# A change to a kernel

A Trainium2 kernel in raw Bass. Each change is traced through the code before it is run; then its result is given, and at the end why.

## The inputs

From the reference program:

~~~python
D_MODEL = 1024
BATCH = 1
SEQ = 2048
DEPTH = 2
GRID_W = 64
CTX_LEN = 256
HEAD_DIM = 64
N_Q_HEADS = 12
N_KV_HEADS = 4
Q_PER_KV = N_Q_HEADS // N_KV_HEADS
ATTN_W = N_Q_HEADS * HEAD_DIM
KV_W = N_KV_HEADS * HEAD_DIM
ROPE_THETA = 10000.0
ROPE_PAIRS = HEAD_DIM // 4
Q_BLOCK = 128
N_FGROUPS = 4
FGROUP_W = 64
FNET_W = N_FGROUPS * FGROUP_W
EVEN_MIX_W = ATTN_W + FNET_W
EVEN_IN_W = 2 * ATTN_W + 2 * KV_W + 2 * FNET_W
EVEN_SPLITS = [ATTN_W, 2 * ATTN_W, 2 * ATTN_W + KV_W, 2 * ATTN_W + 2 * KV_W, 2 * ATTN_W + 2 * KV_W + FNET_W]
MLSTM_HEADS = 4
MLSTM_HEAD_DIM = 256
MLSTM_W = MLSTM_HEADS * MLSTM_HEAD_DIM
CHUNK = 128
N_GATES = 4 * MLSTM_HEADS
ODD_IN_W = 5 * MLSTM_W + N_GATES
ODD_SPLITS = [MLSTM_W, 2 * MLSTM_W, 3 * MLSTM_W, 4 * MLSTM_W, 5 * MLSTM_W]
N_EVEN = (DEPTH + 1) // 2
N_ODD = DEPTH // 2
ALPHA = (2.0 * DEPTH) ** 0.25
BETA = (8.0 * DEPTH) ** -0.25
EPS = 1e-6
kernel_name = 'hybrid_gqa_fnet_mlstm_prefix_dit'
_drawn_inputs = setup_inputs
def setup_inputs(seed: int = 0) -> dict:
    key = jax.random.key(seed)
    ks = jax.random.split(key, 17)
    nrm = lambda k, shape, std: jax.random.normal(k, shape, jnp.float32) * std
    lin = jnp.linspace(3.0, 6.0, MLSTM_HEADS, dtype=jnp.float32)
    zer = jnp.zeros((MLSTM_HEADS,), jnp.float32)
    gate_base = jnp.concatenate([zer, lin, zer, lin])
    return {
        'x': nrm(ks[0], (BATCH, SEQ, D_MODEL), 1.0),
        'c': nrm(ks[1], (BATCH, D_MODEL), 1.0),
        'ctx': nrm(ks[2], (BATCH, CTX_LEN, D_MODEL), 1.0),
        'c_ctx': nrm(ks[3], (D_MODEL,), 1.0),
        'ada_w': nrm(ks[4], (DEPTH, D_MODEL, 3 * D_MODEL), 0.5 * D_MODEL ** -0.5),
        'ada_b': nrm(ks[5], (DEPTH, 3 * D_MODEL), 0.02),
        'post_ln_gain': 1.0 + nrm(ks[6], (DEPTH, D_MODEL), 0.02),
        'post_ln_bias': nrm(ks[7], (DEPTH, D_MODEL), 0.02),
        'even_w_in': nrm(ks[8], (N_EVEN, D_MODEL, EVEN_IN_W), D_MODEL ** -0.5),
        'even_q_gain': 1.0 + nrm(ks[9], (N_EVEN, HEAD_DIM), 0.02),
        'even_k_gain': 1.0 + nrm(ks[10], (N_EVEN, HEAD_DIM), 0.02),
        'even_f_gain': 1.0 + nrm(ks[11], (N_EVEN, N_FGROUPS, FGROUP_W), 0.02),
        'even_w_fmix': nrm(ks[12], (N_EVEN, N_FGROUPS, FGROUP_W, FGROUP_W), FGROUP_W ** -0.5),
        'even_w_out': nrm(ks[13], (N_EVEN, EVEN_MIX_W, D_MODEL), BETA * EVEN_MIX_W ** -0.5),
        'odd_w_in': nrm(ks[14], (N_ODD, D_MODEL, ODD_IN_W), D_MODEL ** -0.5),
        'odd_gate_bias': gate_base + nrm(ks[15], (N_ODD, N_GATES), 0.1),
        'odd_w_out': nrm(ks[16], (N_ODD, MLSTM_W, D_MODEL), BETA * MLSTM_W ** -0.5),
    }
def setup_inputs(seed=0):
    import zlib
    import numpy as np
    out = dict(_drawn_inputs(seed))
    spreads = {}
    factors = {'even_q_gain': 8.0, 'even_k_gain': 8.0, 'even_f_gain': 21.807}
    for name, (base, spread) in spreads.items():
        noise = np.random.default_rng([zlib.crc32(name.encode()), seed]).standard_normal(out[name].shape)
        drawn = base * np.exp(spread * noise) if base else spread * noise
        out[name] = __import__('jax').numpy.asarray(drawn.astype(out[name].dtype))
    for name, factor in factors.items():
        out[name] = (out[name] * factor).astype(out[name].dtype)
    return out
~~~

## The kernel

This version passes the check below. Parts that the changes do not touch are left out, as marked.

~~~python
from contextlib import ExitStack
import numpy as np
import concourse.bass as bass
from concourse import mybir
F32 = mybir.dt.float32
F32R = mybir.dt.float32r
ALU = mybir.AluOpType
ACT = mybir.ActivationFunctionType
AX = mybir.AxisListType
P = 128
D = 1024
KD = D // P
# ... lines 13 to 18 left out
HD = 64
# ... lines 20 to 29 left out
C_QK, C_V, C_U, C_GATE = 0, QW + KVW, QW + 2 * KVW, QW + 2 * KVW + FW
# ... lines 31 to 34 left out
class Memory:
    def __init__(self, nc):
        self.nc, self.stack, self.all, self.sems = nc, ExitStack(), ExitStack(), []
    def sb(self, name, shape, dt=F32):
        return self.stack.enter_context(self.nc.sbuf_tensor(name, shape, dt))
    def ps(self, name, shape=(P, 512)):
        return self.stack.enter_context(self.nc.psum_tensor(name, list(shape), F32))
    def sem(self, name, count=None):
        new = [self.nc.alloc_semaphore(name if count is None else f"{name}{i}") for i in range(count or 1)]
        self.sems += new
        return new[0] if count is None else new
# ... lines 46 to 56 left out
class Steps:
    def __init__(self, eng, sem, base=0):
        self.eng, self.sem, self.base, self.n = eng, sem, base, 0
    def did(self, ins):
        ins.then_inc(self.sem, 1)
# ... lines 62 to 64 left out
def modulation(nc, m, a, s, keep):
    ct = m.sb("mod_c", [P, KD, 2])
    sil = m.sb("mod_silu", [P, KD, 2])
    sil_row = m.sb("mod_silu_row", [P, 2, KD, P])
    wbuf = m.sb("mod_w", [P, 2, KD, CH])
# ... lines 70 to 85 left out
        if n % NCH < 4:
            n_col += 1
            used.append((col_mm, n_col))
        else:
            n_row += 2 if n < NCH else 1
            used.append((row_mm, n_row))
    PER_LAYER = 6
    with nc.Block() as block:
        @block.sync
        def _(sp):
            sp.dma_start(ct[:], a["c_cols"]).then_inc(small, 16)
            sp.dma_start(bcol[:], a["ada_b_cols"]).then_inc(small, 16)
            for l in range(2):
                sp.dma_start(brow[:, l, :], a["ada_b"][l:l + 1, 2 * D:3 * D].broadcast_to([P, D])).then_inc(small, 16)
            for n in range(2 * NCH):
                l, c = n // NCH, n % NCH
                if n >= 2:
                    sp.wait_ge(*used[n - 2])
                sp.dma_start(wbuf[:, n % 2], a["ada_w"][l, :, c * CH:(c + 1) * CH].rearrange("(k p) n -> p k n", p=P)).then_inc(w_ld[n % 2], 16)
        @block.scalar
        def _(act):
            act.wait_ge(small, 64)
            nc.scalar.activation(sil[:], ct[:], ACT.Silu).then_inc(silu_done, 1)
            for n, (l, src, h) in enumerate(rows):
                act.wait_ge(row_done, n + 1)
                act.dma_start(s["gates"][l * 2 + src, :, h * CH:(h + 1) * CH], gate[:, n, :]).then_inc(st, 16)
            act.wait_ge(st, 16 * len(rows))
        @block.vector
        def _(dve):
            dve.wait_ge(silu_done, 1)
            for src in range(2):
                nc.vector.tensor_copy(sil_row[:, src], sil[:, :, src:src + 1].broadcast_to([P, KD, P])).then_inc(rows_done, 1)
            nr = 0
            for l in range(2):
                dve.wait_ge(*used[l * NCH + 3])
                nc.vector.tensor_tensor(cols[:, l], pcol[:, 0:32].rearrange("p (t s) -> p t s", s=2),
                                        bcol[:, l, :].unsqueeze(2).broadcast_to([P, 16, 2]), ALU.add).then_inc(col_done, 1)
                dve.wait_ge(col_done, PER_LAYER * l + 1)
                nc.vector.tensor_scalar(cols[:, l, 8:16], cols[:, l, 8:16], 1.0, None, ALU.add).then_inc(col_done, 1)
                dve.wait_ge(col_done, PER_LAYER * l + 2)
                for which in range(2):
                    v = cols[:, l, 8 * which:8 * which + 8, :]
                    nc.vector.tensor_copy(keep["mod"][:, l, which, CT:NT, :], v[:, :, 0].unsqueeze(1).broadcast_to([P, LT, KD])).then_inc(col_done, 1)
                    nc.vector.tensor_copy(keep["mod"][:, l, which, 0:CT, :], v[:, :, 1].unsqueeze(1).broadcast_to([P, CT, KD])).then_inc(col_done, 1)
                for h in range(2):
                    for src in range(2 - l):
                        dve.wait_ge(row_mm, nr + 1)
                        nc.vector.tensor_tensor(gate[:, nr, :], prow[nr % 2][:], brow[:, l, h * CH:(h + 1) * CH], ALU.add).then_inc(row_done, 1)
                        nr += 1
        @block.tensor
        def _(pe):
            pe.wait_ge(rows_done, 2)
            nr = 0
            for n in range(2 * NCH):
                l, c = n // NCH, n % NCH
                pe.wait_ge(w_ld[n % 2], 16 * (n // 2 + 1))
                if c < 4:
                    if l == 1 and c == 0:
                        pe.wait_ge(col_done, 1)
                    for j in range(4):
                        t = 4 * c + j
                        for k in range(KD):
                            mm = nc.tensor.matmul(pcol[:, 2 * t:2 * t + 2], wbuf[:, n % 2, k, j * P:(j + 1) * P], sil[:, k, :],
                                                  start=(k == 0), stop=(k == KD - 1))
                    mm.then_inc(col_mm, 1)
                else:
                    for src in range(2 - l):
                        if nr >= 2:
                            pe.wait_ge(row_done, nr - 1)
                        for k in range(KD):
                            mm = nc.tensor.matmul(prow[nr % 2][:], sil_row[:, src, k, :], wbuf[:, n % 2, k, :], start=(k == 0), stop=(k == KD - 1))
                        mm.then_inc(row_mm, 1)
                        nr += 1
    m.end()
def normalised(nc, m, layer, x_src, mod, h_hi, h_lo, first, count, ident):
    tag = f"ln{layer}{first}_"
    x = m.sb(tag + "x", [P, 2, D])
    xn = m.sb(tag + "xn", [P, 2, D])
    hf = m.sb(tag + "h", [P, 2, KD, P])
    stats = m.sb(tag + "stats", [P, 2, 2, 6])
# ... lines 166 to 172 stand in the diff
    tr_done, hf_done = m.sem(tag + "tr", 2), m.sem(tag + "hf", 2)
    hi_done, lo_done, ready = m.sem(tag + "hi", 2), m.sem(tag + "lo", 2), m.sem(tag + "ready")
    with nc.Block() as block:
        @block.sync
        def _(sp):
            with sp.Fori(0, count // 2) as v:
                for p in range(2):
                    sp.wait_ge(x_used[p], v)
                    sp.dma_start(x[:, p, :], x_src[bass.ds((2 * v + p + first) * P, P), :]).then_inc(x_ld[p], 16)
        @block.vector
        def _(dve):
            def statistics(n, p, v):
                dve.wait_ge(x_ld[p], 16 * v + 16)
                for h in range(2):
# ... lines 187 to 193 stand in the diff
                dve.wait_ge(rstd_done, n + 1)
                dve.wait_ge(tr_done[p], v)
                nc.vector.tensor_scalar(xn[:, p, :], x[:, p, :], mv[:, p, 0:1], rstd[:, p, :], ALU.subtract, ALU.mult).then_inc(x_used[p], 1)
            def modulate(n, p, v):
# ... lines 198 to 204 stand in the diff
            def body(n, p, v):
                statistics(n + 1, 1 - p, v + p)
                modulate(n, p, v)
                normalise(n + 1, 1 - p, v + p)
            statistics(0, 0, 0)
            normalise(0, 0, 0)
            with dve.Fori(0, count // 2 - 1) as v:
                for p in range(2):
                    body(2 * v + p, p, v)
            body(count - 2, 0, count // 2 - 1)
            modulate(count - 1, 1, count // 2 - 1)
        @block.gpsimd
        def _(pool):
# ... lines 218 to 237 stand in the diff
            with pe.Fori(0, count // 2) as v:
# ... lines 239 to 244 stand in the diff
def split_mm(nc, out, s_hi, s_lo, m_hi, m_lo, start, stop):
    nc.tensor.matmul(out, s_hi, m_hi, start=start, stop=False)
    nc.tensor.matmul(out, s_hi, m_lo, start=False, stop=False)
    return nc.tensor.matmul(out, s_lo, m_hi, start=False, stop=stop)
def projected(nc, m, tag, w_src, out, h_hi, h_lo, wbuf, chunks, first, tiles, gates=None):
    wst, whi, wlo = wbuf
    nt = len(tiles)
    NS = nt // 2
    stage = m.sb(tag + "stage", [P, NS, CH])
    acc = [m.ps(tag + f"acc{i}") for i in range(NS)]
    w_ld, hi_done, lo_done = m.sem(tag + "w_ld"), m.sem(tag + "w_hi"), m.sem(tag + "w_lo")
    used = m.sem(tag + "w_used", 2)
    mm_done, out_done, stored = m.sem(tag + "mm", NS), m.sem(tag + "out", NS), m.sem(tag + "stored", NS)
    c0, nch = chunks[0], len(chunks)
    if gates is not None:
        wg, wg_hi, wg_lo, graw, gbias, wg_src, gbias_src = gates
        gacc = [m.ps(tag + f"gacc{i}") for i in range(2)]
        g_ld, g_split, g_mm, g_out = m.sem(tag + "g_ld"), m.sem(tag + "g_split"), m.sem(tag + "g_mm"), m.sem(tag + "g_out")
        spans = [(t0, min(4, nt - t0)) for t0 in range(0, nt, 4)]
    def over_chunks(eng, body):
        with eng.Fori(0, nch // 2) as v:
            for p in range(2):
                body(2 * v + p, v, p)
        if nch % 2:
            body(nch - 1, nch // 2, 0)
    with nc.Block() as block:
        @block.sync
        def _(sp):
            def store(c, v, p):
                for j in range(nt):
                    q = j % NS
                    sp.wait_ge(out_done[q], 2 * c + j // NS + 1)
                    sp.dma_start(out[(first + tiles[j]) * P:(first + tiles[j] + 1) * P, bass.ds((c + c0) * CH, CH)], stage[:, q, :]).then_inc(stored[q], 16)
            over_chunks(sp, store)
            for q in range(NS):
                sp.wait_ge(stored[q], 16 * 2 * nch)
        @block.scalar
        def _(act):
            if gates is not None:
                act.dma_start(wg[:], wg_src).then_inc(g_ld, 16)
                act.dma_start(gbias[:], gbias_src).then_inc(g_ld, 16)
            def load(c, v, p):
                act.wait_ge(lo_done, c)
                act.dma_start(wst[:], w_src[:, bass.ds((c + c0) * CH, CH)].rearrange("(k p) n -> p k n", p=P)).then_inc(w_ld, 16)
                act.wait_ge(w_ld, 16 * c + 16)
                act.wait_ge(used[p], v)
                nc.scalar.activation(whi[:, p], wst[:], ACT.Copy).then_inc(hi_done, 1)
            over_chunks(act, load)
        @block.gpsimd
        def _(pool):
            def split(c, v, p):
                pool.wait_ge(w_ld, 16 * c + 16)
                pool.wait_ge(hi_done, c + 1)
                nc.gpsimd.tensor_tensor(wlo[:, p], wst[:], whi[:, p].bitcast(F32), ALU.subtract).then_inc(lo_done, 1)
            over_chunks(pool, split)
        @block.vector
        def _(dve):
            if gates is not None:
                dve.wait_ge(g_ld, 32)
                nc.vector.tensor_copy(wg_hi[:], wg[:]).then_inc(g_split, 1)
                dve.wait_ge(g_split, 1)
                nc.vector.tensor_tensor(wg_lo[:], wg[:], wg_hi[:].bitcast(F32), ALU.subtract).then_inc(g_split, 1)
                for i, (t0, n) in enumerate(spans):
                    dve.wait_ge(g_mm, i + 1)
                    nc.vector.tensor_scalar(graw[:, (first + t0) * P:(first + t0 + n) * P], gacc[i % 2][:, 0:n * P], gbias[:], None, ALU.add).then_inc(g_out, 1)
            def out_of_psum(c, v, p):
                for j in range(nt):
                    q = j % NS
                    if j < nt - 1:
                        dve.wait_ge(mm_done[q], (2 if q < NS - 1 else 1) * c + j // NS + 1)
                    else:
                        dve.wait_ge(used[p], v + 1)
                    dve.wait_ge(stored[q], 16 * (2 * c + j // NS))
                    nc.vector.tensor_copy(stage[:, q, :], acc[q][:]).then_inc(out_done[q], 1)
            over_chunks(dve, out_of_psum)
        @block.tensor
        def _(pe):
            if gates is not None:
                pe.wait_ge(g_split, 2)
                for i, (t0, n) in enumerate(spans):
                    if i >= 2:
                        pe.wait_ge(g_out, i - 1)
                    for k in range(KD):
                        mm = split_mm(nc, gacc[i % 2][:, 0:n * P], wg_hi[:, k, :], wg_lo[:, k, :],
                                      h_hi[:, k, t0:t0 + n, :].rearrange("p t n -> p (t n)"), h_lo[:, k, t0:t0 + n, :].rearrange("p t n -> p (t n)"),
                                      k == 0, k == KD - 1)
                    mm.then_inc(g_mm, 1)
            def products(c, v, p):
                pe.wait_ge(lo_done, c + 1)
                for j in range(nt):
                    q = j % NS
                    pe.wait_ge(out_done[q], 2 * c + j // NS)
                    for k in range(KD):
                        mm = split_mm(nc, acc[q][:], h_hi[:, k, tiles[j], :], h_lo[:, k, tiles[j], :], whi[:, p, k, :], wlo[:, p, k, :], k == 0, k == KD - 1)
                    mm.then_inc(mm_done[q] if j < nt - 1 else used[p], 1)
            over_chunks(pe, products)
def projections(nc, m, a, s, keep, layer, graw):
    ncols = (W0_COLS, W1_COLS)[layer]
    x_src, w_src, out = ((a["x"], a["w0"], s["proj0"]), (s["x1"], a["w1"], s["proj1"]))[layer]
    for part, (first, count) in enumerate(PARTS):
        tag = f"pj{layer}{part}_"
        h_hi = m.sb(tag + "h_hi", [P, KD, count, P], F32R)
        h_lo = m.sb(tag + "h_lo", [P, KD, count, P], F32R)
        outer, m.stack = m.stack, ExitStack()
        normalised(nc, m, layer, x_src, keep["mod"], h_hi, h_lo, first, count, keep["ident"])
        m.end()
        wbuf = (m.sb(tag + "wst", [P, KD, CH]), m.sb(tag + "whi", [P, 2, KD, CH], F32R), m.sb(tag + "wlo", [P, 2, KD, CH], F32R))
        if layer == 0:
            projected(nc, m, tag, w_src, out, h_hi, h_lo, wbuf, range(ncols // CH), first, range(count))
        else:
            gates = (m.sb(tag + "wg", [P, KD, P]), m.sb(tag + "wg_hi", [P, KD, P], F32R), m.sb(tag + "wg_lo", [P, KD, P], F32R), graw,
                     m.sb(tag + "gbias", [P, 1]), a["w_gate"].rearrange("(k p) n -> p k n", p=P), a["gate_bias"])
            if part == 0:
                with_weights, m.stack = m.stack, ExitStack()
                projected(nc, m, tag, w_src, out, h_hi, h_lo, wbuf, range(0, 4), first, range(count), gates)
                m.free()
                m.stack = with_weights
                projected(nc, m, tag + "b", w_src, out, h_hi, h_lo, wbuf, range(4, 10), first, range(CT, count))
            else:
                projected(nc, m, tag, w_src, out, h_hi, h_lo, wbuf, range(0, 10), first, range(count), gates)
# ... lines 365 to 370 left out
def heads(nc, m, a, s, keep, kres, vres):
# ... lines 372 to 381 left out
    half, eps = m.sb("hd_half", [P, C_GATE // HD]), m.sb("hd_eps", [P, C_GATE // HD])
# ... lines 383 to 386 left out
    NGR = (NQ + 2 * NKV) // 4
    tp = [m.ps(f"hd_tp{i}") for i in range(NGR)]
    const, ld = m.sem("hd_const"), m.sem("hd_ld", 2)
    raw_used = m.sem("hd_raw_used", 2)
    sq_done, ss_done, rs_done, ready = m.sem("hd_sq_done"), m.sem("hd_ss_done"), m.sem("hd_rs_done"), m.sem("hd_ready")
    chain, nrm_done, un_done, prod_done, rot_done = (m.sem("hd_" + x) for x in ("chain", "nrm_done", "un_done", "prod_done", "rot_done"))
    hi_done, lo_done = m.sem("hd_hi_done"), m.sem("hd_lo_done")
    tr_done, tr_out, stored, un_stored = m.sem("hd_tr", NGR), m.sem("hd_tr_out", NGR), m.sem("hd_stored", 2), m.sem("hd_un_stored", 2)
    ident = keep["ident"]
    bq = C_QK + D
    with nc.Block() as block:
        @block.sync
        def _(sp):
            sp.dma_start(gq[:], a["qk_gain"].broadcast_to([P, D])).then_inc(const, 16)
            sp.dma_start(gf[:], a["f_gain"].broadcast_to([P, FW])).then_inc(const, 16)
            with sp.Fori(0, NT // 2) as v:
# ... lines 403 to 408 left out
        def _(act):
            with act.Fori(0, NT // 2) as v:
                for p in range(2):
# ... lines 412 to 415 left out
                    for g in range(NGR):
                        act.wait_ge(tr_done[g], n)
                    nc.scalar.activation(vres[:, n, :, 0:HD], raw[:, p, C_V:C_U].rearrange("p (h d) -> p h d", d=HD), ACT.Copy).then_inc(hi_done, 1)
                    act.wait_ge(rot_done, n + 1)
                    nc.scalar.activation(parts[:, 0:NHD, 0:HD], rot[:, p], ACT.Copy).then_inc(hi_done, 1)
                    nc.scalar.activation(parts[:, NQ:NHD, HD:P], rot[:, p, NQ:NHD, :], ACT.Copy).then_inc(hi_done, 1)
                    for g in (0, 2, 4):
                        act.wait_ge(tr_done[g], n + 1)
                        if g == 0:
                            act.wait_ge(stored[p], 16 * v)
                        src = tp[g][:].rearrange("p (h n) -> p h n", n=P)
# ... lines 427 to 437 left out
        def _(pool):
            nc.gpsimd.memset(half[:], -0.5).then_inc(ready, 1)
            nc.gpsimd.memset(eps[:], HD * EPS).then_inc(ready, 1)
            pool.wait_ge(ready, 2)
            with pool.Fori(0, NT // 2) as v:
                for p in range(2):
                    n = 2 * v + p
                    pool.wait_ge(ss_done, n + 1)
                    nc.gpsimd.tensor_tensor(rs[:], ss[:], eps[:], ALU.add).then_inc(ready, 1)
                    pool.wait_ge(ready, n + 3)
                    nc.gpsimd.tensor_tensor(rs[:], rs[:], half[:], ALU.pow).then_inc(rs_done, 1)
# ... lines 449 to 453 left out
        def _(dve):
# ... lines 455 to 458 left out
            with dve.Fori(0, NT // 2) as v:
                for p in range(2):
# ... lines 461 to 464 left out
                    nc.vector.tensor_reduce(ss[:], sq[:].rearrange("p (h d) -> p h d", d=HD), AX.X, ALU.add).then_inc(ss_done, 1)
# ... lines 466 to 479 left out
                    c.did(nc.vector.tensor_tensor(rot[:, p, :, 0:32], prod[:, 0], prod[:, 2], ALU.subtract))
                    nc.vector.tensor_tensor(rot[:, p, :, 32:64], prod[:, 1], prod[:, 3], ALU.add).then_inc(rot_done, 1)
                    assert c.n == K
                    dve.wait_ge(hi_done, 3 * n + 1)
                    nc.vector.tensor_tensor(vres[:, n, :, HD:P], raw[:, p, C_V:C_U].rearrange("p (h d) -> p h d", d=HD), vres[:, n, :, 0:HD].bitcast(F32), ALU.subtract).then_inc(raw_used[p], 1)
                    dve.wait_ge(hi_done, 3 * n + 3)
                    dve.wait_ge(rot_done, n + 1)
                    nc.vector.tensor_tensor(parts[:, 0:NQ, HD:P], rot[:, p, 0:NQ, :], parts[:, 0:NQ, 0:HD].bitcast(F32), ALU.subtract).then_inc(lo_done, 1)
                    for i in range(2):
                        nc.vector.tensor_tensor(parts[:, NHD:, i * HD:(i + 1) * HD], rot[:, p, NQ:NHD, :], parts[:, NQ:NHD, 0:HD].bitcast(F32), ALU.subtract).then_inc(lo_done, 1)
                    for g in (1, 3):
                        dve.wait_ge(tr_done[g], n + 1)
                        src = tp[g][:].rearrange("p (h n) -> p h n", n=P)
# ... lines 493 to 495 left out
        def _(pe):
            with pe.Fori(0, NT // 2) as v:
                for p in range(2):
                    n = 2 * v + p
                    pe.wait_ge(lo_done, 3 * n + 3)
                    for g in range(NGR):
                        pe.wait_ge(tr_out[g], n)
                        for i in range(4):
                            tr = nc.tensor.transpose(tp[g][:, i * P:(i + 1) * P], parts[:, 4 * g + i, :].bitcast(F32), ident[:])
                        tr.then_inc(tr_done[g], 1)
def attention(nc, m, a, s, keep, kres, vres, tag, q0, nq, nk):
# ... lines 507 to 523 left out
    tp = [m.ps(tag + f"tp{i}") for i in range(2)]
    acc = m.ps(tag + "acc")
    fold_ld, v_done = m.sem(tag + "fold_ld"), m.sem(tag + "v")
    q_ld, s_done, mx_done, bias_done = m.sem(tag + "q_ld", 2), m.sem(tag + "s"), m.sem(tag + "mx"), m.sem(tag + "bias")
    e_done, t_done, hi_done, lo_done = m.sem(tag + "e"), m.sem(tag + "t"), m.sem(tag + "hi"), m.sem(tag + "lo")
    pv_done, r_done, ot_done, fold_done = m.sem(tag + "pv"), m.sem(tag + "r"), m.sem(tag + "ot"), m.sem(tag + "fold")
    o_done, stored = m.sem(tag + "o"), m.sem(tag + "stored", 2)
    scale = HD ** -0.5
# ... lines 532 to 534 left out
    def over_heads(eng, before, body, after):
        with eng.Fori(0, NKV) as g:
# ... lines 537 to 540 left out
            if V > 2:
                with eng.Fori(1, V - 1) as v:
# ... lines 543 to 551 left out
    with nc.Block() as block:
# ... lines 553 to 577 left out
        def _(act):
            def hi(g, i, p, v, b):
# ... lines 580 to 582 left out
                nc.scalar.activation(e_hi[:, t0:t0 + w, p, :], tp[(p * G + b) % 2][:, 0:w * P].rearrange("p (t n) -> p t n", n=P), ACT.Copy).then_inc(hi_done, 1)
# ... lines 584 to 586 left out
            def body(g, i, p, v):
                act.wait_ge(bias_done, g * M + i + 1)
                for b, (t0, w) in enumerate(groups):
# ... lines 590 to 592 left out
                    nc.scalar.activation(e[:, p, t0 * P:(t0 + w) * P], sc[b][:, 0:w * P], ACT.Exp, bias=nbias[:, p:p + 1], scale=scale,
# ... lines 594 to 601 left out
        def _(dve):
# ... lines 603 to 606 left out
            def bias(g, i, p):
# ... lines 608 to 611 left out
                nc.vector.tensor_scalar(nbias[:, p:p + 1], mx[:, G:G + 1], -scale, None, ALU.mult).then_inc(bias_done, 1)
            def lo(g, i, p, b):
                t0, w = groups[b]
                dve.wait_ge(hi_done, (g * M + i) * G + b + 1)
                nc.vector.tensor_tensor(e_lo[:, t0:t0 + w, p, :], tp[(p * G + b) % 2][:, 0:w * P].rearrange("p (t n) -> p t n", n=P), e_hi[:, t0:t0 + w, p, :].bitcast(F32), ALU.subtract).then_inc(lo_done, 1)
# ... lines 617 to 628 left out
            def before(g):
# ... lines 630 to 632 left out
                bias(g, 0, 0)
            def body(g, i, p, v):
                for b in range(G):
                    if not is_last(i):
                        maximum(g, i + 1, b)
                        if b == G - 1:
                            bias(g, i + 1, 1 - p)
# ... lines 640 to 645 left out
        def _(pe):
# ... lines 647 to 655 left out
            def turned(g, i, p, b):
                t0, w = groups[b]
                pe.wait_ge(e_done, (g * M + i) * G + b + 1)
                wait(pe, lo_done, (g * M + i) * G - 1, b if not (fixed(i) and i * G + b < 2) else 0)
                for t in range(w):
                    mm = nc.tensor.transpose(tp[(p * G + b) % 2][:, t * P:(t + 1) * P], e[:, p, (t0 + t) * P:(t0 + t + 1) * P], keep["ident"][:])
                mm.then_inc(t_done, 1)
            def values(g, v, b):
                t0, w = groups[b]
                pe.wait_ge(lo_done, (g * M + 2 * v + 1) * G + b + 1)
# ... lines 666 to 696 left out
def fourier(nc, m, a, s, keep):
# ... lines 698 to 707 left out
    pg, py, po = m.ps("fo_pg"), [m.ps(f"fo_py{i}") for i in range(2)], [m.ps(f"fo_po{i}") for i in range(2)]
# ... lines 709 to 712 left out
    with nc.Block() as block:
# ... lines 714 to 727 left out
        def _(dve):
            dve.wait_ge(ld, 80)
            c = Steps(dve, chain)
            c.did(nc.vector.tensor_tensor(z[:, H + 1, 0, :], u[:, 0], u[:, 1], ALU.add))
            c.did(nc.vector.tensor_tensor(z[:, H + 2, 0, :], u[:, 0], u[:, 1], ALU.subtract))
            x = u[:, CT:]
            c.did(nc.vector.tensor_tensor(ev[:], x[:, 1:H], x[:, LT - 1:H:-1], ALU.add))
            c.did(nc.vector.tensor_tensor(od[:], x[:, 1:H], x[:, LT - 1:H:-1], ALU.subtract))
            for r in range(H + 1):
                c.did(nc.vector.tensor_tensor(z[:, r, 0, :], x[:, 0], x[:, H], ALU.add if r % 2 == 0 else ALU.subtract))
            c.did(nc.vector.memset(z[:, 0:H + 1:H, 1:3, :], 0.0))
            for i in range(1, H):
                c.wait()
                for r in range(H + 1):
                    co = float(np.cos(2 * np.pi * ((i * r) % LT) / LT))
                    c.did(nc.vector.scalar_tensor_tensor(z[:, r, 0, :], ev[:, i - 1], co, z[:, r, 0, :], ALU.mult, ALU.add))
                for r in range(1, H):
# ... lines 745 to 747 left out
                    else:
                        c.did(nc.vector.scalar_tensor_tensor(z[:, r, 1, :], od[:, i - 1], si, z[:, r, 1, :], ALU.mult, ALU.add))
# ... lines 750 to 802 left out
def mixer_out(nc, m, a, s, keep, layer, out):
# ... lines 804 to 809 left out
    NIN = 2 if L0 else 4
    ins = m.sb(tag + "in", [P, 2, NIN, D])
# ... lines 812 to 814 left out
    y_hi, y_lo = m.sb(tag + "y_hi", [P, 2, KD, P], F32R), m.sb(tag + "y_lo", [P, 2, KD, P], F32R)
    wst = m.sb(tag + "wst", [P, KD, CH])
    whi, wlo = m.sb(tag + "whi", [P, KD, D], F32R), m.sb(tag + "wlo", [P, KD, D], F32R)
# ... lines 818 to 821 left out
    eps, held = m.sb(tag + "eps", [P, 1]), m.sb(tag + "held", [P, 1])
    stats, mv, rstd, half = m.sb(tag + "stats", [P, 2, 6]), m.sb(tag + "mv", [P, 2]), m.sb(tag + "rstd", [P, 1]), m.sb(tag + "half", [P, 1])
    tp, acc = [m.ps(tag + f"tp{i}", (P, 2, 512)) for i in range(2)], [m.ps(tag + f"acc{i}", (P, 2, 512)) for i in range(2)]
    const, w_ld, w_hi, w_lo = m.sem(tag + "const"), m.sem(tag + "w_ld"), m.sem(tag + "w_hi"), m.sem(tag + "w_lo")
    in_ld, x_ld, y_done, x_used = m.sem(tag + "in_ld", 2), m.sem(tag + "x_ld", 2), m.sem(tag + "y_done", 2), m.sem(tag + "x_used", 2)
    sg_done, tr_done, hi_done, lo_done = m.sem(tag + "sg_done"), m.sem(tag + "tr"), m.sem(tag + "hi"), m.sem(tag + "lo")
    mm_done, chain, var_done, rstd_done = m.sem(tag + "mm"), m.sem(tag + "chain"), m.sem(tag + "var"), m.sem(tag + "rstd_d")
    nrm_done, fin_done, stored, ready, h_sum, zz = m.sem(tag + "nrm"), m.sem(tag + "fin"), m.sem(tag + "stored", 2), m.sem(tag + "ready"), m.sem(tag + "hsum"), m.sem(tag + "zz")
    acc_out = m.sem(tag + "acc_out")
    def over_tiles(eng, body, after=None):
        for p in range(2):
            body(p, p, 0)
        with eng.Fori(1, N // 2) as v:
# ... lines 835 to 839 left out
    with nc.Block() as block:
        @block.sync
        def _(sp):
# ... lines 843 to 846 left out
            def body(n, p, v):
                sp.wait_ge(y_done[p], v)
                rows = bass.ds((n + t0) * P, P)
                if L0:
                    sp.dma_start(ins[:, p, 0, 0:QW], s["attn"][rows, :]).then_inc(in_ld[p], 16)
                    sp.dma_start(ins[:, p, 0, QW:D], s["four"][rows, :]).then_inc(in_ld[p], 16)
                    sp.dma_start(ins[:, p, 1, :], s["proj0"][rows, C_GATE:W0_COLS]).then_inc(in_ld[p], 16)
                else:
                    for d in range(2):
                        sp.dma_start(ins[:, p, d, :], s["h"][d, bass.ds(n * P, P), :]).then_inc(in_ld[p], 16)
                    sp.dma_start(ins[:, p, 2:4, :], s["proj1"][rows, C1_O:W1_COLS].rearrange("p (i n) -> p i n", i=2)).then_inc(in_ld[p], 16)
                sp.wait_ge(x_used[p], v)
                sp.dma_start(x[:, p, :], x_src[rows, :]).then_inc(x_ld[p], 16)
# ... lines 860 to 866 left out
        def _(act):
            act.wait_ge(const, 16 * (4 if L0 else 3))
            fn = ACT.Silu if L0 else ACT.Sigmoid
            def body(n, p, v):
# ... lines 871 to 873 left out
                nc.scalar.activation(sg[:], ins[:, p, NIN // 2:NIN, :], fn).then_inc(sg_done, 1)
                act.wait_ge(tr_done, n + 1)
                if not (isinstance(n, int) and n < 2):
                    act.wait_ge(mm_done, n - 1)
                nc.scalar.activation(y_hi[:, p], tp[p][:].rearrange("p a (k n) -> p (a k) n", n=P), ACT.Copy).then_inc(hi_done, 1)
            over_tiles(act, body)
        @block.gpsimd
        def _(pool):
            nc.gpsimd.memset(half[:], -0.5).then_inc(ready, 1)
            nc.gpsimd.memset(eps[:], EPS).then_inc(ready, 1)
            pool.wait_ge(ready, 2)
            pool.wait_ge(const, 16 * (4 if L0 else 3))
            def post(n, p, v):
                pool.wait_ge(var_done, n + 1)
                nc.gpsimd.tensor_tensor(rstd[:], mv[:, 1:2], eps[:], ALU.add).then_inc(ready, 1)
                pool.wait_ge(ready, n + 3)
                nc.gpsimd.tensor_tensor(rstd[:], rstd[:], half[:], ALU.pow).then_inc(rstd_done, 1)
                pool.wait_ge(nrm_done, n + 1)
                nc.gpsimd.tensor_tensor(fin[:, p, :], fin[:, p, :], beta[:], ALU.add).then_inc(fin_done, 1)
# ... lines 893 to 895 left out
            def body(n, p, v):
                if not L0:
                    pool.wait_ge(sg_done, n + 1)
                    nc.gpsimd.tensor_tensor(ins[:, p, 3, :], ins[:, p, 3, :], sg[:, 1, :], ALU.mult).then_inc(zz, 1)
# ... lines 900 to 905 left out
        def _(dve):
            for h in range(2):
# ... lines 908 to 910 left out
                nc.vector.tensor_tensor(wlo[:, :, h * CH:(h + 1) * CH], wst[:], whi[:, :, h * CH:(h + 1) * CH].bitcast(F32), ALU.subtract).then_inc(w_lo, 1)
            dve.wait_ge(const, 16 * (4 if L0 else 3))
            K = 3
            def post(n, p, v):
# ... lines 915 to 920 left out
                dve.wait_ge(x_ld[p], 16 * v + 16)
                nc.vector.scalar_tensor_tensor(r[:], x[:, p, :], ALPHA, r[:], ALU.mult, ALU.add).then_inc(x_used[p], 1)
# ... lines 923 to 927 left out
                nc.vector.bn_aggr(mv[:], stats[:].rearrange("p a b -> p (a b)")).then_inc(var_done, 1)
                dve.wait_ge(rstd_done, n + 1)
                c.did(nc.vector.tensor_scalar(r[:], r[:], mv[:, 0:1], rstd[:], ALU.subtract, ALU.mult))
# ... lines 931 to 934 left out
            def body(n, p, v):
                dve.wait_ge(in_ld[p], 48 * v + 48)
                dve.wait_ge(sg_done, n + 1)
                if not (isinstance(n, int) and n < 2):
                    dve.wait_ge(tr_done, n - 1)
                if L0:
                    nc.vector.tensor_tensor(y[:, p, :], ins[:, p, 0, :], sg[:, 0, :], ALU.mult).then_inc(y_done[p], 1)
                else:
                    nc.vector.tensor_tensor(ins[:, p, 0, :], ins[:, p, 0, :], ins[:, p, 1, :], ALU.add).then_inc(h_sum, 1)
                    dve.wait_ge(h_sum, 2 * n + 1)
                    nc.vector.tensor_tensor(ins[:, p, 0, :], ins[:, p, 0, :], sg[:, 0, :], ALU.mult).then_inc(h_sum, 1)
                    dve.wait_ge(h_sum, 2 * n + 2)
                    dve.wait_ge(zz, n + 1)
                    nc.vector.tensor_tensor(y[:, p, :], ins[:, p, 0, :], ins[:, p, 3, :], ALU.mult).then_inc(y_done[p], 1)
                dve.wait_ge(hi_done, n + 1)
                nc.vector.tensor_tensor(y_lo[:, p], tp[p][:].rearrange("p a (k n) -> p (a k) n", n=P), y_hi[:, p].bitcast(F32), ALU.subtract).then_inc(lo_done, 1)
# ... lines 951 to 954 left out
        def _(pe):
            def products(n, p):
                if first(n):
                    pe.wait_ge(w_lo, 2)
                pe.wait_ge(lo_done, n + 1)
                if not (isinstance(n, int) and n < 2):
                    pe.wait_ge(acc_out, n - 1)
                for h in range(2):
                    for k in range(KD):
                        mm = split_mm(nc, acc[p][:, h, :], y_hi[:, p, k, :], y_lo[:, p, k, :], whi[:, k, h * CH:(h + 1) * CH], wlo[:, k, h * CH:(h + 1) * CH], k == 0, k == KD - 1)
                mm.then_inc(mm_done, 1)
            def body(n, p, v):
                pe.wait_ge(y_done[p], v + 1)
                if not (isinstance(n, int) and n < 2):
                    pe.wait_ge(lo_done, n - 1)
                for k in range(KD):
                    tr = nc.tensor.transpose(tp[p][:, k // 4, (k % 4) * P:(k % 4 + 1) * P], y[:, p, k * P:(k + 1) * P], keep["ident"][:])
                tr.then_inc(tr_done, 1)
# ... lines 973 to 976 left out
def gate_rows(nc, m, a, keep, graw, mrow, cols, dec):
    R = NR
# ... lines 979 to 985 left out
    tp = [m.ps(f"gr_tp{i}") for i in range(2)]
    pd = m.ps("gr_pd")
    ld, ready, v_done, s_done = m.sem("gr_ld"), m.sem("gr_ready"), m.sem("gr_v"), m.sem("gr_s")
    diff_done, scaled = m.sem("gr_diff"), m.sem("gr_scaled")
    tr_done, tr_out, d_mm = m.sem("gr_tr"), m.sem("gr_tr_out"), m.sem("gr_d_mm")
# ... lines 991 to 994 left out
    with nc.Block() as block:
# ... lines 996 to 999 left out
        def _(pool):
            for t in (arrs[0], arrs[1], mrow, decr):
                nc.gpsimd.memset(t[:], 0.0).then_inc(ready, 1)
        @block.scalar
        def _(act):
            nc.scalar.activation(tmp[:], graw[64:64 + R, :], ACT.Abs).then_inc(s_done, 1)
            act.wait_ge(s_done, 1)
            nc.scalar.activation(tmp[:], tmp[:], ACT.Exp, scale=-1.0).then_inc(s_done, 1)
            act.wait_ge(s_done, 2)
            nc.scalar.activation(tmp[:], tmp[:], ACT.Ln, bias=1.0).then_inc(s_done, 1)
            for n, (dst, sc) in enumerate(((arrs[0][64:64 + R, :], 1.0), (arrs[1][0:R, :], 1.0), (arrs[1][64:64 + R, :], -1.0), (decr[0:R, :], 1.0))):
                act.wait_ge(diff_done, n + 1)
                nc.scalar.activation(dst, dst, ACT.Exp, scale=sc).then_inc(s_done, 1)
        @block.vector
        def _(dve):
            c = Steps(dve, v_done)
            def do(ins):
                c.did(ins)
# ... lines 1018 to 1022 left out
            do(V.tensor_scalar(neg[:], rst[:], -1.0, MASKED, ALU.add, ALU.mult))
            do(V.tensor_scalar(lf[:], graw[64:64 + R, :], 0.0, None, ALU.min))
            dve.wait_ge(s_done, 3)
            do(V.tensor_tensor(lf[:], lf[:], tmp[:], ALU.subtract))
            do(V.tensor_tensor_scan(cum[FW_, :], rst[FW_, :], lf[FW_, :], 0.0, ALU.mult, ALU.add))
            do(V.tensor_tensor_scan(cum[BW_, ::-1], rst[BW_, ::-1], lf[BW_, ::-1], 0.0, ALU.mult, ALU.add))
            dve.wait_ge(ready, 4)
            av = arrs[0][0:R, :]
            do(V.tensor_tensor(av, graw[0:R, :], cum[:], ALU.subtract))
            do(V.tensor_tensor_scan(cmax[FW_, :], neg[FW_, :], arrs[0][FW_, :], -MASKED, ALU.add, ALU.max))
            do(V.tensor_tensor_scan(cmax[BW_, ::-1], neg[BW_, ::-1], arrs[0][BW_, ::-1], -MASKED, ALU.add, ALU.max))
# ... lines 1034 to 1040 left out
            do(V.tensor_tensor_scan(m_t[:], amax_t[:], tot_t[:], 0.0, ALU.max, ALU.add))
# ... lines 1042 to 1048 left out
            do(V.tensor_tensor(ch(cmax[:]), ch(av), bc(m_last[:]), ALU.subtract))
            V.tensor_copy(arrs[0][64:64 + R, :], cmax[:]).then_inc(diff_done, 1)
            V.tensor_tensor(ch(arrs[1][0:R, :]), bc(m_in[:]), ch(mrow[0:R, :]), ALU.subtract).then_inc(diff_done, 1)
            do(V.tensor_tensor(tmp[:], cum[:], mrow[0:R, :], ALU.add))
            V.tensor_copy(arrs[1][64:64 + R, :], tmp[:]).then_inc(diff_done, 1)
            V.tensor_tensor(decr[0:R, :], m_in[:], m_last[:], ALU.subtract).then_inc(diff_done, 1)
            dve.wait_ge(s_done, 4)
            V.tensor_scalar(arrs[0][64:64 + R, :], arrs[0][64:64 + R, :], float(MD) ** -0.5, None, ALU.mult).then_inc(scaled, 1)
            for n, (i, t0, w) in enumerate(blocks):
                dve.wait_ge(tr_done, n + 1)
                src = tp[n % 2][:, 0:w * P].rearrange("p (t g r) -> p t g r", g=4, r=32)
# ... lines 1060 to 1064 left out
        def _(pe):
            out_n = 0
            for n, (i, t0, w) in enumerate(blocks):
# ... lines 1068 to 1073 left out
                for t in range(w):
                    tr = nc.tensor.transpose(tp[n % 2][:, t * P:(t + 1) * P], arrs[i][:, (t0 + t) * P:(t0 + t + 1) * P], keep["ident"][:])
                tr.then_inc(tr_done, 1)
# ... lines 1077 to 1081 left out
def mlstm(nc, m, a, s, keep, mrow, cols, dec):
# ... lines 1083 to 1096 left out
    tp = [m.ps(f"ml_tp{i}") for i in range(2)]
    psc, pmx, pin, pst = m.ps("ml_psc"), m.ps("ml_pmx"), m.ps("ml_pin"), m.ps("ml_pst")
    pup = m.ps("ml_pup", (P, 2, 512))
    const, ready = m.sem("ml_const"), m.sem("ml_ready")
    ld = [[m.sem(f"ml_ld{d}{p}") for p in range(2)] for d in range(2)]
    col_done, tr_done, tr_out, sc_mm, mx_mm = (m.sem("ml_" + x) for x in ("col", "tr", "tr_out", "sc", "mx"))
# ... lines 1103 to 1110 left out
    with nc.Block() as block:
        @block.sync
        def _(sp):
            sp.dma_start(sel[:], a["sel"]).then_inc(const, 16)
            sp.dma_start(mask[:], a["mask"].rearrange("d p n -> p d n")).then_inc(const, 16)
            sp.wait_ge(ready, 2)
# ... lines 1117 to 1125 left out
            with sp.Fori(0, TURNS) as v:
# ... lines 1127 to 1131 left out
        def _(pool):
            nc.gpsimd.memset(vb[:, :, :, :, MD:MD + 1], 1.0).then_inc(ready, 1)
            nc.gpsimd.memset(vb[:, :, :, :, MD + 1:VC], 0.0).then_inc(ready, 1)
# ... lines 1135 to 1145 left out
            with pool.Fori(0, TURNS) as v:
# ... lines 1147 to 1156 left out
        def _(act):
            with act.Fori(0, TURNS) as v:
                b = NU * v
                def evacuate(u):
                    act.wait_ge(tr_done, b + u + 1)
                    act.wait_ge(st_mm, b + max(u - 1, 0))
                    nc.scalar.activation(qkt[:, u % 2], tp[u % 2][:].rearrange("p (k n) -> p k n", n=P), ACT.Copy).then_inc(tr_out, 1)
                def decays(u):
# ... lines 1165 to 1168 left out
                    nc.scalar.activation(dw[:, u % 2, :], pmx[:, 0:P], ACT.Exp, bias=ccol[:, p, d, 0, d, hh:hh + 1], scale=-1.0).then_inc(dw_done, 1)
                def from_state(u):
# ... lines 1171 to 1173 left out
                    nc.scalar.activation(inter[:, u % 2, :], pst[:, 0:VC], ACT.Copy, scale=ccol[:, p, d, 1, d, hh:hh + 1]).then_inc(inter_done, 1)
# ... lines 1175 to 1183 left out
        def _(dve):
# ... lines 1185 to 1190 left out
            def update(u, base, cv):
# ... lines 1192 to 1195 left out
                for k, sem in enumerate((up_half, up_done)):
                    V.scalar_tensor_tensor(state[:, d, hh, k, :], state[:, d, hh, k, :], dcol[:, p, d, d * MH + hh:d * MH + hh + 1], pup[:, k, 0:VC], ALU.mult, ALU.add).then_inc(sem, 1)
# ... lines 1198 to 1202 left out
            with dve.Fori(0, TURNS) as v:
# ... lines 1204 to 1212 left out
                def outputs(u):
# ... lines 1214 to 1217 left out
                    V.tensor_tensor(total[:, u % 2, :], pin[:, 0:VC], inter[:, u % 2, :], ALU.add).then_inc(total_done, 1)
# ... lines 1219 to 1238 left out
        def _(pe):
# ... lines 1240 to 1250 left out
            with pe.Fori(0, TURNS) as v:
                b = NU * v
                def turned(u):
# ... lines 1254 to 1256 left out
                    for k, src in enumerate((qb, qb, kb, kb)):
                        x = nc.tensor.transpose(tp[u % 2][:, k * P:(k + 1) * P], src[:, d, p, hh * MD + (k % 2) * P:hh * MD + (k % 2 + 1) * P], keep["ident"][:])
                    x.then_inc(tr_done, 1)
# ... lines 1260 to 1289 left out
def laid_out(x, c, ctx, c_ctx, ada_w, ada_b, post_ln_gain, post_ln_bias, even_w_in, even_q_gain, even_k_gain,
# ... lines 1291 to 1293 left out
    a["c_cols"] = np.stack([c[0].reshape(KD, P).T, c_ctx.reshape(KD, P).T], -1)
# ... lines 1295 to 1330 left out
        R = length // P
# ... lines 1332 to 1345 left out
def program(nc, a, out):
# ... lines 1347 to 1360 left out
    for name, shape in (("mod", [P, 2, 2, NT, KD]), ("ident", [P, P])):
# ... lines 1362 to 1406 left out
~~~

## The check

Each version is built for the chip and then run in the instruction-level simulator with its race detector on. The run must end, and the outputs must be finite and agree with the reference within bounds. A version can fail by a data race, a semaphore race, a deadlock, NaN or inf, wrong values, a read of memory that it has not written, or a refusal by the build. The simulator fills memory that was never written with NaN and refuses most reads of bytes that still belong to an earlier tile.

## Change 1, to the kernel above

~~~diff
--- before.py
+++ after.py
@@ -166,7 +166,8 @@
     mv = m.sb(tag + "mv", [P, 2, 2])
     rstd = m.sb(tag + "rstd", [P, 2, 1])
     mcol = m.sb(tag + "mcol", [P, 2, 2, KD])
-    half, eps = m.sb(tag + "half", [P, 1]), m.sb(tag + "eps", [P, 1])
+    half, eps, warm = m.sb(tag + "half", [P, 1]), m.sb(tag + "eps", [P, 1]), m.sb(tag + "warm", [P, 1])
+    hf2_done, warm_done = m.sem(tag + "hf2", 2), m.sem(tag + "warm_done")
     tp = [m.ps(tag + f"tp{i}", (P, 2, 512)) for i in range(2)]
     x_ld, x_used = m.sem(tag + "x_ld", 2), m.sem(tag + "x_used", 2)
     stats_done, mcol_done, var_done, rstd_done = m.sem(tag + "stats"), m.sem(tag + "mcol"), m.sem(tag + "var"), m.sem(tag + "rstd_done")
@@ -187,7 +188,7 @@
                     nc.vector.bn_stats(stats[:, p, h, :], x[:, p, h * 512:(h + 1) * 512]).then_inc(stats_done, 1)
                 dve.wait_ge(stats_done, 2 * n + 2)
                 if not (isinstance(n, int) and n < 2):
-                    dve.wait_ge(hf_done[p], v)
+                    dve.wait_ge(hf2_done[p], v)
                 nc.vector.tensor_copy(mcol[:, p], mod[:, layer, :, n + first, :]).then_inc(mcol_done, 1)
                 nc.vector.bn_aggr(mv[:, p, :], stats[:, p].rearrange("p a b -> p (a b)")).then_inc(var_done, 1)
             def normalise(n, p, v):
@@ -198,7 +199,7 @@
                 dve.wait_ge(mcol_done, n + 1)
                 dve.wait_ge(tr_done[p], v + 1)
                 dve.wait_ge(lo_done[p], v)
-                for k in range(KD):
+                for k in range(KD // 2):
                     ins = nc.vector.tensor_scalar(hf[:, p, k, :], tp[p][:, k // 4, (k % 4) * P:(k % 4 + 1) * P],
                                                   mcol[:, p, 1, k:k + 1], mcol[:, p, 0, k:k + 1], ALU.mult, ALU.add)
                 ins.then_inc(hf_done[p], 1)
@@ -218,20 +219,37 @@
             nc.gpsimd.memset(half[:], -0.5).then_inc(ready, 1)
             nc.gpsimd.memset(eps[:], EPS).then_inc(ready, 1)
             pool.wait_ge(ready, 2)
-            with pool.Fori(0, count // 2) as v:
-                for p in range(2):
-                    n = 2 * v + p
-                    pool.wait_ge(var_done, n + 1)
-                    nc.gpsimd.tensor_tensor(rstd[:, p, :], mv[:, p, 1:2], eps[:], ALU.add).then_inc(ready, 1)
-                    pool.wait_ge(ready, n + 3)
-                    nc.gpsimd.tensor_tensor(rstd[:, p, :], rstd[:, p, :], half[:], ALU.pow).then_inc(rstd_done, 1)
-                    pool.wait_ge(hi_done[p], v + 1)
-                    nc.gpsimd.tensor_tensor(h_lo[:, :, n, :], hf[:, p], h_hi[:, :, n, :].bitcast(F32), ALU.subtract).then_inc(lo_done[p], 1)
+            def inverse_deviation(n, p):
+                pool.wait_ge(var_done, n + 1)
+                nc.gpsimd.tensor_tensor(rstd[:, p, :], mv[:, p, 1:2], eps[:], ALU.add).then_inc(ready, 1)
+                pool.wait_ge(ready, n + 3)
+                nc.gpsimd.tensor_tensor(rstd[:, p, :], rstd[:, p, :], half[:], ALU.pow).then_inc(rstd_done, 1)
+            def low_part(n, p, v):
+                pool.wait_ge(hi_done[p], v + 1)
+                nc.gpsimd.tensor_tensor(h_lo[:, :, n, :], hf[:, p], h_hi[:, :, n, :].bitcast(F32), ALU.subtract).then_inc(lo_done[p], 1)
+            inverse_deviation(0, 0)
+            inverse_deviation(1, 1)
+            with pool.Fori(0, count // 2 - 1) as v:
+                for p in range(2):
+                    inverse_deviation(2 * v + p + 2, p)
+                    low_part(2 * v + p, p, v)
+            for p in range(2):
+                low_part(count - 2 + p, p, count // 2 - 1)
         @block.scalar
         def _(act):
+            act.wait_ge(ready, 1)
+            nc.scalar.activation(warm[:], half[:], ACT.Identity).then_inc(warm_done, 1)
             with act.Fori(0, count // 2) as v:
                 for p in range(2):
+                    act.wait_ge(mcol_done, 2 * v + p + 1)
+                    act.wait_ge(tr_done[p], v + 1)
+                    act.wait_ge(lo_done[p], v)
+                    for k in range(KD // 2, KD):
+                        ins = nc.scalar.activation(hf[:, p, k, :], tp[p][:, k // 4, (k % 4) * P:(k % 4 + 1) * P],
+                                                   ACT.Identity, bias=mcol[:, p, 0, k:k + 1], scale=mcol[:, p, 1, k:k + 1])
+                    ins.then_inc(hf2_done[p], 1)
                     act.wait_ge(hf_done[p], v + 1)
+                    act.wait_ge(hf2_done[p], v + 1)
                     nc.scalar.activation(h_hi[:, :, 2 * v + p, :], hf[:, p], ACT.Copy).then_inc(hi_done[p], 1)
         @block.tensor
         def _(pe):
@@ -239,6 +257,7 @@
                 for p in range(2):
                     pe.wait_ge(x_used[p], v + 1)
                     pe.wait_ge(hf_done[p], v)
+                    pe.wait_ge(hf2_done[p], v)
                     for k in range(KD):
                         tr = nc.tensor.transpose(tp[p][:, k // 4, (k % 4) * P:(k % 4 + 1) * P], xn[:, p, k * P:(k + 1) * P], ident[:])
                     tr.then_inc(tr_done[p], 1)
~~~

### Trace

1. The diff in order.
 - Allocation: `warm` [P,1], semaphores `hf2_done` (two) and `warm_done`.
 - `statistics`: the wait before the `mcol[:, p]` copy moves from `hf_done[p]` to `hf2_done[p]`.
 - `modulate`: the DVE loop shrinks to k = 0..3.
 - Pool: its loop becomes `inverse_deviation` two tiles ahead of `low_part`, on `rstd`, `mv`, `hf`, `h_lo`.
 - ACT: a warm-up Identity on `half`, then k = 4..7 of `hf` from `tp[p]`, and one more wait before the `h_hi` copy.
 - PE: an added wait on `hf2_done[p]` before `tp[p]` is overwritten.

2. Allocation. The new tile is 4 bytes per partition and the new semaphores number three. The names `hf20`, `hf21` and `warm_done` clash with no printed name under the tag. `m.sem` appends them to `self.sems` like the others. The tag lacks `part`, but `first` differs by part.

3. The moved wait in `statistics`. Question: can `tensor_copy(mcol[:, p], ...)` for tile n overwrite scalars still being read for tile n-2? There are now two readers.
 - ACT's four activations end in `ins.then_inc(hf2_done[p], 1)`. For tile 2 (p=0, v=1) the wait is `hf2_done[0] >= 1`, which is ACT's tile 0. For tile 3 it is `hf2_done[1] >= 1`. The last call, `statistics(count - 1, 1, count // 2 - 1)`, waits for count/2-1, the ACT half of tile count-3. The counts match.
 - DVE's own four `tensor_scalar` reads of tile n-2 lost their wait, and `hf2_done` does not imply `hf_done`, since ACT waits on `hf_done` only afterwards. However, `dve.wait_ge(stats_done, 2 * n + 2)` stands just above. For tile 2 it needs 6, and the bn_stats giving 5 and 6 issue in body(1), after modulate(0) in body(0). The Trainium skill gives the Vector queue as strict FIFO, and the kernel's own single `hf_done` increment after several instructions uses that completion order. DVE's reads are therefore finished before the copy.

4. `modulate` on DVE. k = 0..3 gives `k // 4` = 0, so only half 0 of `tp[p]` is read and only `hf[:, p, 0:4]` is written. `hf_done[p]` still rises once per tile, so its waits in PE and ACT keep their counts.

5. ACT's half. k = 4..7 reads `tp[p][:, 1, 0:512]`. `tp` is (P, 2, 512) fp32, so each half is 2 KiB, one bank. DVE is in bank half 0 while ACT is in half 1. The PSUM page of the Trainium skill says that two engines collide in one bank and quadrant, and that different banks run clean. PE may be writing at that time only into `tp[1-p]`, which is other banks. No collision arises.

6. Who writes what ACT reads.
 - `mcol[:, p]` for tile n: ACT waits `mcol_done >= 2v+p+1`. That is 1 for tile 0, 2 for tile 1, 3 for tile 2: one increment per tile, in DVE order.
 - `tp[p]`: `tr_done[p] >= v+1`, raised after all eight transposes.
 - `hf[:, p, 4:8]` reuse: `lo_done[p] >= v` means Pool finished reading tile n-2. Pool had itself waited on `hi_done`, so ACT's own Copy read of `hf` is also finished.
 - The Copy into `h_hi` waits for `hf_done[p] >= v+1` and `hf2_done[p] >= v+1`, which covers both halves, ACT's own writes included.

7. Values and legality. DVE computes `tp * mcol[.,1,k] + mcol[.,0,k]`. ACT computes func(scale*in + bias) with scale `mcol[:, p, 1, k:k+1]` and bias `mcol[:, p, 0, k:k+1]`: the same expression under Identity. Scale and bias as per-partition operands are accepted for an ACTIVATE. The kernel already passes a column as `scale` in `mlstm` and as `bias` in `attention`. Input in PSUM and output in SBUF are legal for ScalarE. Identity is among the functions at the 1-ULP budget in the Trainium skill.

8. Warm-up. `act.wait_ge(ready, 1)` should mean that the memset of `half` is complete. Could the `eps` memset supply the first increment? Each Pool core finishes its share of `half` before beginning `eps`, and an instruction completes only when all eight cores have signalled, so count 1 belongs to `half`. `half` is never rewritten. `warm` has no reader and `warm_done` no waiter. At block end it is in the same position as the final `lo_done` increments, which no printed line waits on; the code of `Block` and of `m.end` is not printed.

9. Pool reordering: data. `inverse_deviation(n, p)` writes `rstd[:, p]`, last read by normalise(n-2). It waits `var_done >= n+1`, raised by bn_aggr of tile n, which DVE issues after normalise(n-2). For tile 2, normalise(0) is issued before body(0), well before statistics(2). `mv[:, p]` is rewritten by bn_aggr of n+2 only after normalise(n) waited `rstd_done >= n+1`, so Pool has read it. The `ready` counts: tile 0 waits 3 (two memsets plus its add), tile 1 waits 4, tile 2 waits 5; one add per tile in tile order, so the sequence still fits. With the `low_part` calls, the loop covers inverse tiles 2..count-1 and low tiles 0..count-3, and the tail covers count-2 and count-1 with v = count/2-1. Every tile appears once.

10. Deadlock question: the Pool order is inv0, inv1, inv2, low0, inv3, low1, inv4, low2.
 - low0 sits behind inv2, which needs statistics(2). That needs `hf2_done[0] >= 1`: ACT tile 0, needing mcol 1, tr 1 and `lo_done[0] >= 0`. All come without low0.
 - normalise(2) needs `rstd_done >= 3`: inv2, reached. modulate(2) needs `lo_done[0] >= 1`: low0 follows inv2 and needs `hi_done[0]`, which needs modulate(0), already issued.
 - inv3 needs statistics(3), which precedes modulate(2) on DVE and needs ACT tile 1. ACT tile 1 is preceded by ACT tile 0's Copy, needing `hf_done[0] >= 1`, already issued. No cycle forms.
 - Middle, tile n: statistics(n+1) needs ACT tile n-1, which needs low(n-3). That sits behind inv(n-1), whose statistics are already issued. modulate(n) needs low(n-2), behind inv(n), also already issued.
 - Last: modulate(count-1) needs `lo_done[1]` of tile count-3, the loop's final `low_part`, ahead of the tail.

11. PE. `tp[p]` overwrite for trip v waits `hf_done[p] >= v` and `hf2_done[p] >= v`: both readers of the previous trip. At v = 0 both pass. The added wait is on ACT tile n-2, whose conditions (tr of n-2, low of n-4) precede tile n, so it blocks nothing circularly.

12. Weighing. No place stayed open. The riskiest access is the `mcol[:, p]` overwrite after the `hf_done` wait was dropped: `hf2_done[p]` closes it against ACT, and `stats_done >= 2n+2` on the in-order queue closes it against DVE's own reads. The PSUM sharing is closed by the bank split at k = 4. The forecast is that the version passes.

Verdict before the run: it passes the check (chance of passing: 90 in 100).

### Result

The version passed the check.

## Why change 1 passed

A near version failed with a data race:

~~~text
RaceCondition: Single-core race (core 0)
WRITE(ln00_x) without proper synchronization with prior op READ(ln00_x) which is Activation instruction #8, but this WRITE is only synchronized with Activation instructions through #7. The current op is SDMA packets on HWDGE queue of SP (qSPDynamicHW) engines 0,1,2,3,4,5,6,7,8,9,10,11,12,13,14,15 (#19 on engine 0).
Prior Instruction I-723 : ACT Activation wait:S[ln00_x_ld0]>=16 out=[dt.float32@ln00_warm_set:[[1, 128], [1, 1]]] in=[dt.float32@ln00_x_set:[[2048, 128], [1, 1]], 0, 1, 0] func=ActivationFunctionType.Identity  update:S[ln00_warm_done]++1
[cut]
~~~

From that version to this one:

~~~diff
--- before.py
+++ after.py
@@ -238,6 +238,6 @@
         @block.scalar
         def _(act):
-            act.wait_ge(x_ld[0], 16)
-            nc.scalar.activation(warm[:], x[:, 0, 0:1], ACT.Identity).then_inc(warm_done, 1)
+            act.wait_ge(ready, 1)
+            nc.scalar.activation(warm[:], half[:], ACT.Identity).then_inc(warm_done, 1)
             with act.Fori(0, count // 2) as v:
                 for p in range(2):
~~~

The spot that broke most easily is the warm-up read on ACT. In the near version it was `nc.scalar.activation(warm[:], x[:, 0, 0:1], ACT.Identity)` behind `act.wait_ge(x_ld[0], 16)`. That wait orders the read after the first load, but nothing orders the next load of slot 0 after the read. SP reloads `x[:, p, :]` behind `sp.wait_ge(x_used[p], v)`, and `x_used` is raised only by DVE's `normalise`. The message names this pair: the WRITE of `ln00_x` by SP's queue is synchronized with Activation instructions only through #7, while the prior READ is #8, I-723, the Identity into `ln00_warm_set`. The write is likely tile 2's load, the first reuse of slot 0; the message does not print the trip.

This version reads `half[:]` instead. `half` is written once, by the memset of -0.5, and its other printed user, the pow on Pool, only reads it, so no later write needs ordering. `act.wait_ge(ready, 1)` puts the read after that memset, the first instruction to raise `ready`.

The rule comes from the message: a buffer's new write must be ordered after every reader, including one on an engine whose progress the refill's semaphore does not count. The split of `hf` and the moved `mcol` wait hold as well: `hf2_done[p]` covers ACT, and `stats_done` on the in-order Vector queue covers DVE.

The trace in hindsight. Step 8 decided the place the near version broke: "`half` is never rewritten", and count 1 of `ready` belongs to its memset. Step 12 ranked the `mcol` overwrite as riskiest, but that too was properly closed in step 3. Recounted: the Pool waits 3, 4, 5 for tiles 0, 1, 2; the last `hf2_done[1]` wait at count/2-1, which is tile count-3; the loop's final `low_part`, also tile count-3. Step 8 left open what `Block` and `m.end` do with the unwaited `warm_done`; the simulator accepted it. The bank split in step 5 also ran clean there; a chip was not run.

To carry over. When an engine is given a new read of a double-buffered tile, even a throwaway warm-up, check that the semaphore releasing the slot for its next load counts that read, or that the source is a buffer never written again.
